# Expert-weight ring reduced from five slots to four in address order, with the ple-gate weights loaded into the projection weight buffer during the routing block

A Trainium2 kernel in raw Bass, reviewed for correctness before it was run.

## The reference

~~~python
import jax, jax.numpy as jnp
from jax import lax
import numpy as np
D_MODEL = 1024
BATCH = 1
SEQ = 512
DEPTH = 1
DEC_BATCH = 8
DEC_SEQ = 4
PAST_LEN = 4096
PAGE_SIZE = 128
HG_HEADS = 8
HG_DK = 128
HG_DV = 128
HG_WIDTH = HG_HEADS * HG_DK
HG_CHUNK = 64
SC_WIDTH = 1024
CONV_W = 3
N_GROUPS = 4
EXPERTS_PER_GROUP = 8
N_EXPERTS = N_GROUPS * EXPERTS_PER_GROUP
TOP_K = 2
D_EXPERT = 256
PLE_DIM = 256
EPS = 1e-6
IN_SIZES = (HG_WIDTH, HG_WIDTH, HG_WIDTH, HG_WIDTH, SC_WIDTH, SC_WIDTH, SC_WIDTH, D_MODEL, D_MODEL)
IN_COLS = 4 * HG_WIDTH + 3 * SC_WIDTH + 2 * D_MODEL
kernel_name = 'hgrn2_shortconv_hiermoe_ple_decode_step'
def rmsnorm(x, g):
    xf = x.astype(jnp.float32)
    r = lax.rsqrt(jnp.mean(xf * xf, axis=-1, keepdims=True) + EPS)
    return (xf * r).astype(x.dtype) * g
def hgrn_lower_bounds(lb_param):
    s = jax.nn.softmax(lb_param.astype(jnp.float32), axis=0)
    c = jnp.cumsum(s, axis=0)
    return c - c[0:1]
def hgrn2_scan(q, k, v, logf, s0):
    b, l = q.shape[0], q.shape[1]
    c = HG_CHUNK if l % HG_CHUNK == 0 else l
    n = l // c
    def to_chunks(t):
        return t.reshape(b, n, c, HG_HEADS, t.shape[-1]).transpose(1, 0, 3, 2, 4)
    qc, kc, vc, gc = to_chunks(q), to_chunks(k), to_chunks(v), to_chunks(logf)
    causal = jnp.tril(jnp.ones((c, c), dtype=bool))
    def step(s, inp):
        qi, ki, vi, gi = inp
        cum = jnp.cumsum(gi, axis=2)
        diff = cum[:, :, :, None, :] - cum[:, :, None, :, :]
        decay = jnp.exp(jnp.where(causal[:, :, None], diff, -jnp.inf))
        attn = jnp.sum(qi[:, :, :, None, :] * ki[:, :, None, :, :] * decay, axis=-1)
        o = (jnp.einsum('bhts,bhsv->bhtv', attn, vi)
             + jnp.einsum('bhtd,bhdv->bhtv', qi * jnp.exp(cum), s))
        last = cum[:, :, -1:, :]
        s_new = (jnp.exp(last[:, :, 0, :])[..., None] * s
                 + jnp.einsum('bhsd,bhsv->bhdv', ki * jnp.exp(last - cum), vi))
        return s_new, o
    s_fin, o = lax.scan(step, s0, (qc, kc, vc, gc))
    o = o.transpose(1, 0, 3, 2, 4).reshape(b, l, HG_HEADS, HG_DV)
    return o, s_fin
def hier_moe(h, w_rg, b_rg, w_re, b_re, w_gate, w_up, w_down):
    f32 = jnp.float32
    shp = h.shape
    t = h.reshape(-1, D_MODEL)
    n = t.shape[0]
    g_logits = (t @ w_rg).astype(f32) + b_rg.astype(f32)
    g_prob = jax.nn.softmax(g_logits, axis=-1)
    g_idx = jnp.argmax(g_logits, axis=-1)
    g_w = jnp.take_along_axis(g_prob, g_idx[:, None], axis=-1)
    e_logits = ((t @ w_re).astype(f32) + b_re.astype(f32)).reshape(n, N_GROUPS, EXPERTS_PER_GROUP)
    e_logits = jnp.take_along_axis(e_logits, g_idx[:, None, None], axis=1)[:, 0]
    e_prob = jax.nn.softmax(e_logits, axis=-1)
    top_p, top_i = lax.top_k(e_prob, TOP_K)
    top_p = top_p / jnp.sum(top_p, axis=-1, keepdims=True) * g_w
    within = jnp.sum(jax.nn.one_hot(top_i, EXPERTS_PER_GROUP, dtype=f32) * top_p[..., None], axis=1)
    combine = (jax.nn.one_hot(g_idx, N_GROUPS, dtype=f32)[:, :, None] * within[:, None, :])
    combine = combine.reshape(n, N_EXPERTS).astype(h.dtype)
    hid = jax.nn.silu(jnp.einsum('td,edf->tef', t, w_gate)) * jnp.einsum('td,edf->tef', t, w_up)
    out = jnp.einsum('tef,te,efd->td', hid, combine, w_down)
    return out.reshape(shp)
def trunk_layer(x, p, s_hg, conv_buf, lb, g_mix, w_in, g_hg_out, w_br_a, w_conv, w_br_b, w_out,
                g_ffn, w_rg, b_rg, w_re, b_re, w_gate, w_up, w_down, g_ple, w_ple_gate, w_ple_proj):
    f32 = jnp.float32
    bsz, l = x.shape[0], x.shape[1]
    h = rmsnorm(x, g_mix)
    proj = h @ w_in
    offs = np.cumsum(IN_SIZES)[:-1].tolist()
    q, fg, inp, og, cb, cc, ch, ga, gb = jnp.split(proj, offs, axis=-1)
    def heads(t):
        return t.reshape(bsz, l, HG_HEADS, -1).astype(f32)
    lbh = lb.reshape(HG_HEADS, HG_DK).astype(f32)
    fp = heads(fg)
    logf = jnp.logaddexp(jnp.log(lbh), jnp.log1p(-lbh) + jax.nn.log_sigmoid(fp))
    kf = (1.0 - lbh) * jax.nn.sigmoid(-fp)
    o, s_new = hgrn2_scan(jax.nn.silu(heads(q)), kf, heads(inp), logf, s_hg.astype(f32))
    o = rmsnorm(o, g_hg_out.reshape(HG_HEADS, HG_DV).astype(f32)).reshape(bsz, l, HG_WIDTH)
    o = (o * jax.nn.silu(og.astype(f32))).astype(x.dtype)
    y_a = o @ w_br_a
    u = cc * ch
    ext = jnp.concatenate([conv_buf.astype(u.dtype), u], axis=1)
    conv = sum(ext[:, j:j + l] * w_conv[j] for j in range(CONV_W))
    y_b = (cb * conv) @ w_br_b
    new_buf = ext[:, l:]
    x = x + (jax.nn.sigmoid(ga) * y_a + jax.nn.sigmoid(gb) * y_b) @ w_out
    x = x + hier_moe(rmsnorm(x, g_ffn), w_rg, b_rg, w_re, b_re, w_gate, w_up, w_down)
    x = x + jax.nn.sigmoid(rmsnorm(x, g_ple) @ w_ple_gate) * (p @ w_ple_proj)
    return x, s_new.astype(s_hg.dtype), new_buf
def run_trunk(x, p, s_hg, conv_buf, lbs, layer_params, g_final):
    hs, cs = [], []
    for li in range(DEPTH):
        x, s, c = trunk_layer(x, p[li], s_hg[li], conv_buf[li], lbs[li], *[w[li] for w in layer_params])
        hs.append(s)
        cs.append(c)
    return rmsnorm(x, g_final), jnp.stack(hs), jnp.stack(cs)
def setup_inputs(seed: int = 0) -> dict:
    key = jax.random.key(seed)
    ks = jax.random.split(key, 32)
    nrm = lambda k, shape, s=1.0: jax.random.normal(k, shape, jnp.float32) * s
    gain = lambda k, shape: 1.0 + 0.01 * jax.random.normal(k, shape, jnp.float32)
    return {
        'x_prompt': nrm(ks[0], (BATCH, SEQ, D_MODEL)),
        'x_sample': nrm(ks[1], (DEC_BATCH, DEC_SEQ, D_MODEL)),
        'state_hgrn': nrm(ks[2], (DEPTH, DEC_BATCH, HG_HEADS, HG_DK, HG_DV), 0.5),
        'state_conv': nrm(ks[3], (DEPTH, DEC_BATCH, CONV_W - 1, SC_WIDTH)),
        'p_prompt': nrm(ks[4], (DEPTH, BATCH, SEQ, PLE_DIM)),
        'p_sample': nrm(ks[5], (DEPTH, DEC_BATCH, DEC_SEQ, PLE_DIM)),
        'g_mix': gain(ks[6], (DEPTH, D_MODEL)),
        'w_in': nrm(ks[7], (DEPTH, D_MODEL, IN_COLS), D_MODEL ** -0.5),
        'hg_lower': nrm(ks[8], (DEPTH, HG_WIDTH)),
        'g_hg_out': gain(ks[9], (DEPTH, HG_WIDTH)),
        'w_br_a': nrm(ks[10], (DEPTH, HG_WIDTH, D_MODEL), HG_WIDTH ** -0.5),
        'w_conv': nrm(ks[11], (DEPTH, CONV_W, SC_WIDTH), CONV_W ** -0.5),
        'w_br_b': nrm(ks[12], (DEPTH, SC_WIDTH, D_MODEL), SC_WIDTH ** -0.5),
        'w_out': nrm(ks[13], (DEPTH, D_MODEL, D_MODEL), D_MODEL ** -0.5),
        'g_ffn': gain(ks[14], (DEPTH, D_MODEL)),
        'w_router_group': nrm(ks[15], (DEPTH, D_MODEL, N_GROUPS), D_MODEL ** -0.5),
        'b_router_group': nrm(ks[16], (DEPTH, N_GROUPS), 0.01),
        'w_router_expert': nrm(ks[17], (DEPTH, D_MODEL, N_EXPERTS), D_MODEL ** -0.5),
        'b_router_expert': nrm(ks[18], (DEPTH, N_EXPERTS), 0.01),
        'w_gate': nrm(ks[19], (DEPTH, N_EXPERTS, D_MODEL, D_EXPERT), D_MODEL ** -0.5),
        'w_up': nrm(ks[20], (DEPTH, N_EXPERTS, D_MODEL, D_EXPERT), D_MODEL ** -0.5),
        'w_down': nrm(ks[21], (DEPTH, N_EXPERTS, D_EXPERT, D_MODEL), D_EXPERT ** -0.5),
        'g_ple': gain(ks[22], (DEPTH, D_MODEL)),
        'w_ple_gate': nrm(ks[23], (DEPTH, D_MODEL, D_MODEL), D_MODEL ** -0.5),
        'w_ple_proj': nrm(ks[24], (DEPTH, PLE_DIM, D_MODEL), PLE_DIM ** -0.5),
        'g_final': gain(ks[25], (D_MODEL,)),
    }
def reference(x_prompt, x_sample, state_hgrn, state_conv, p_prompt, p_sample, g_mix, w_in, hg_lower,
              g_hg_out, w_br_a, w_conv, w_br_b, w_out, g_ffn, w_router_group, b_router_group,
              w_router_expert, b_router_expert, w_gate, w_up, w_down, g_ple, w_ple_gate, w_ple_proj,
              g_final):
    lbs = hgrn_lower_bounds(hg_lower)
    layer_params = (g_mix, w_in, g_hg_out, w_br_a, w_conv, w_br_b, w_out, g_ffn, w_router_group,
                    b_router_group, w_router_expert, b_router_expert, w_gate, w_up, w_down, g_ple,
                    w_ple_gate, w_ple_proj)
    bp = x_prompt.shape[0]
    s0 = jnp.zeros((DEPTH, bp, HG_HEADS, HG_DK, HG_DV), state_hgrn.dtype)
    c0 = jnp.zeros((DEPTH, bp, CONV_W - 1, SC_WIDTH), x_prompt.dtype)
    y_prompt, hgrn_prompt, conv_prompt = run_trunk(x_prompt, p_prompt, s0, c0, lbs, layer_params, g_final)
    y_sample, hgrn_sample, conv_sample = run_trunk(x_sample, p_sample, state_hgrn, state_conv, lbs,
                                                   layer_params, g_final)
    return (y_prompt, y_sample, hgrn_prompt, conv_prompt, hgrn_sample, conv_sample)
_drawn_inputs = setup_inputs
def setup_inputs(seed=0):
    import zlib
    import numpy as np
    out = dict(_drawn_inputs(seed))
    spreads = {}
    factors = {'g_hg_out': 21.247,
     'b_router_expert': 9.715,
     'g_ple': 64.0,
     'g_final': 31.052,
     'g_ffn': 5.115,
     'b_router_group': 8.0}
    for name, (base, spread) in spreads.items():
        noise = np.random.default_rng([zlib.crc32(name.encode()), seed]).standard_normal(out[name].shape)
        drawn = base * np.exp(spread * noise) if base else spread * noise
        out[name] = __import__('jax').numpy.asarray(drawn.astype(out[name].dtype))
    for name, factor in factors.items():
        out[name] = (out[name] * factor).astype(out[name].dtype)
    return out
~~~

## The kernel before

This version passed the check below.

Parts that the change does not touch are left out, as marked.

~~~python
from contextlib import ExitStack
import numpy as np
import concourse.bass as bass
from concourse import mybir
F32 = mybir.dt.float32
I32 = mybir.dt.int32
U32 = mybir.dt.uint32
U8 = mybir.dt.uint8
ALU = mybir.AluOpType
ACT = mybir.ActivationFunctionType
AX = mybir.AxisListType
P = 128
D = 1024
KT = D // P
TP = 512
NB, TB = 8, 4
TS = NB * TB
T = TP + TS
HF = T // 2
TOK = [128, 128, 128, 128, TS]
NT = len(TOK)
NH, DK = 8, 128
GH = 4
NC = TP // P
LEV = 7
NE, NG, EG = 32, 4, 8
DE = 256
PLE = 256
EPS = 1e-6
CAP = 64
RANKS = 640
UP = 64
FAR = 1 << 20
UW = 2 + TP + NB * (TB + 2)
COL = dict(q=0, fg=1024, v=2048, og=3072, cb=4096, cc=5120, ch=6144, ga=7168, gb=8192)
MIX = [("hT", KT * T), ("X", GH * T), ("cum", GH * T), ("Q", GH * T), ("V", NT * 512), ("Kl", GH * T),
# ... lines 37 to 78 left out
TILE_KINDS = {"xT", "fg", "q", "v", "cc", "ch", "cb", "stat", "og", "gb", "yb", "ga", "ya"}
# ... lines 80 to 85 left out
def layer(nc, a, o):
# ... lines 87 to 133 left out
    with ExitStack() as ctx:
        def sb(name, shape, dt=F32):
            return ctx.enter_context(nc.sbuf_tensor(name, shape, dt))
        def sem(name):
            return ctx.enter_context(nc.semaphore(name))
        W = sb("weights", [P, 2, KT, 512])
# ... lines 140 to 150 left out
        V = R["V"].rearrange("p (n d) -> p n d", n=NT)
        ktT = R["ktT"][:, 0:2048].rearrange("p (h c d) -> p h c d", h=GH, c=NC)
        ktTs = R["ktT"][:, 2048:2560].rearrange("p (h d) -> p h d", h=GH)
        U = R["U"].rearrange("p (j t) -> p j t", j=GH)
        squares1 = R["cum"].rearrange("p (j t) -> p j t", j=GH)
        SG = R["U"][:, 0:GH * T].rearrange("p (j t) -> p j t", j=GH)
        C, oT, m = (R[k].rearrange("p (k t) -> p k t", k=KT) for k in ("C", "oT", "m"))
        S = R["S"].rearrange("p (c d) -> p c d", c=NC)
# ... lines 159 to 173 left out
        rows = area(R["m@"] + 2 * D, P)[0:48, :]
        gain = sb("gain_cols", [P, 48])
        cst = sb("conv_hist", [P, KT, 16])
        ul = sb("conv_tail", [P, KT, 18])
        ss = sb("sum_sq", [P, NT])
        rs = sb("rstd", [P, NT])
        nw = sb("newton", [P, NT])
        half_r = sb("half_rstd", [P, NT])
        El = sb("exp_last", [P, GH, NC + NB])
        eps = sb("eps", [P, 2])
        tails = area(R["tmp@"], D)
        EB = [0, 6144, 17408, 30216]
        W_flat = W[:, :, :, :].rearrange("p s k n -> p (s k n)")
        eb = [area(EB[i], 6144) for i in (2, 3, 0, 1)] + [W_flat[:, 0:6144]]
        wg = [b[:, 0:2048].rearrange("p (k n) -> p k n", k=KT) for b in eb]
        wu = [b[:, 2048:4096].rearrange("p (k n) -> p k n", k=KT) for b in eb]
        wdn = [b[:, 4096:6144].rearrange("p (k n) -> p k n", k=2) for b in eb]
        assert EB[2] == EB[1] + 6144 + NT * D and EB[0] + 6144 == EB[1]
        assert EB[0] + 6144 <= R["Q@"] and EB[2] + 6144 <= R["U@"] and EB[3] == R["oT@"] and EB[3] + 4096 <= R["m@"]
        x1 = area(EB[1] + 6144, NT * D).rearrange("p (n d) -> p n d", n=NT)
        at = EB[2] + 6144
        h2T = area(at, D).rearrange("p (k t) -> p k t", k=KT)
        moved = area(at + D, 512)
        xgT = [area(at + i * 512, 512).rearrange("p (k t) -> p k t", k=KT) for i in range(2)]
        up = [area(at + D + i * DE, DE) for i in range(2)]
        hid = [area(at + D + 512 + i * DE, DE) for i in range(2)]
        assert at + D + 1024 <= R["C@"]
        pt = area(R["C@"], NT * PLE).rearrange("p (n d) -> p n d", n=NT)
        pT = area(R["C@"] + NT * PLE, 2 * T).rearrange("p (k t) -> p k t", k=2)
        at = R["C@"] + NT * PLE + 2 * T
        xg = [area(at, D), area(R["C@"], D)]
        hidT = [area(at + D + i * P, P).rearrange("p (k t) -> p k t", k=2) for i in range(2)]
        sg = [area(at + D + 2 * P + i * DE, DE) for i in range(2)]
        assert at + D + 2 * P + 2 * DE <= EB[3]
        at = R["S@"]
        gffn = area(at, D)
# ... lines 210 to 212 left out
        M = area(at, NT * NE).rearrange("p (t e) -> p t e", t=NT)
# ... lines 214 to 243 left out
        yk = [area(yk_at[2 * t], 2 * D).rearrange("p (k d) -> p k d", k=2) for t in range(NT)]
        h3T = [area(EB[3] + (4 + i) * D, D).rearrange("p (k t) -> p k t", k=KT) for i in range(2)]
        out3 = [area(EB[3] + (6 + i) * D, D) for i in range(2)]
        xgT_f = area(EB[3], D).rearrange("p (k t) -> p k t", k=KT)
        hidT_f = area(EB[3] + D, 2 * P).rearrange("p (k t) -> p k t", k=2)
        ps = ctx.enter_context(nc.psum_tensor("ps", [P, 8, 512], F32))
        h2_dram = nc.dram_tensor("h2_rows", [T, D], F32).ap()
        y_dram = nc.dram_tensor("expert_rows", [2 * T, D], F32).ap()
        tab_dram = nc.dram_tensor("route_table", [NE * RANKS, 4], I32).ap()
# ... lines 253 to 264 left out
        kt_ready, lev_ready, vb_ready = sem("kt_ready"), sem("lev_ready"), sem("vb_ready")
        a2p = sem("act_to_pe")
        p2d = sem("pool_to_dve")
        kl_zeroed = sem("kl_zeroed")
        s0_loaded = [sem(f"s0_loaded{i}") for i in range(2)]
        s0_out, s_out = [sem(f"s0_out{i}") for i in range(2)], sem("s_out")
        dve_state = sem("dve_state")
        x1_loaded, r_loaded = sem("x1_loaded"), sem("router_loaded")
        p_loaded, pt_ready, pt_copied, pp_ready = sem("ple_loaded"), sem("pT_ready"), sem("pT_copied"), sem("ple_proj_ready")
        pp_copied, gf_loaded = sem("ple_proj_copied"), sem("g_final_loaded")
        ple_w = sem("ple_gate_loaded")
        pp_loaded = sem("ple_proj_loaded")
        gu_loaded = [sem(f"gate_up_loaded{i}") for i in range(5)]
        dn_loaded = [sem(f"down_loaded{i}") for i in range(5)]
        tab_ready, tab_set = sem("empty_table_ready"), sem("table_set")
        tails_ready, tails_out = sem("tails_ready"), sem("tails_out")
        def waits_tile(eng, kind, x):
            n = tile_no[kind, x]
            eng.wait_ge(tile_ready[n % 2], n // 2 + 1)
            return 2 * (n % 2), tile_freed[n % 2]
        def after_tile(eng, kind, x):
            n = tile_no[kind, x]
            eng.wait_ge(tile_freed[n % 2], n // 2 + 1)
        def full(eng, key):
            b, i = bank_use[key]
            eng.wait_ge(bank_ready[b], i + 1)
# ... lines 291 to 298 left out
        def rstd(v, link, sums, r):
# ... lines 300 to 302 left out
            for _ in range(3):
                if r.shape[1] == 1:
                    link(v.tensor_scalar(u, sums, r, r, ALU.mult, ALU.mult))
                else:
                    link(v.tensor_tensor(u, r, r, ALU.mult))
                    link(v.tensor_tensor(u, u, sums, ALU.mult))
                link(v.scalar_tensor_tensor(r, u, 1.5, r, ALU.add, ALU.mult))
        def squares_of(x):
            return SG[:, (0, 1, 2, 0)[x], :] if x < 4 else squares1[:, x % 2, :]
        def halves(b):
            return ps[:, b:b + 2, 0:HF]
# ... lines 314 to 325 left out
                return Ql.rearrange("p h (b i) -> p (h b) i", i=hs)
            return Ql[:, :, 0:256].rearrange("p h (b i) -> p h b i", i=hs)
        def at_half(t, c):
            u = UP * c if TOK[t] <= UP else 0
            return slice(u, u + TOK[t])
        def ple_proj(pe, t, b):
            for k in range(2):
                for c in range(2):
                    ins = nc.tensor.matmul(ps[at_half(t, c), b + c, :], pT[:, k, tok(t)], wpp[:, k, 512 * c:512 * c + 512],
                                           start=(k == 0), stop=(k == 1))
            ins.then_inc(pp_ready, 1)
        def load_gate_up(sp, e):
            sp.dma_start(wg[e % 5], a["w_gate"][0, e].rearrange("(p k) n -> p k n", k=KT)).then_inc(gu_loaded[e % 5], 16)
            sp.dma_start(wu[e % 5], a["w_up"][0, e].rearrange("(p k) n -> p k n", k=KT)).then_inc(gu_loaded[e % 5], 16)
        def load_down(sp, e):
            sp.dma_start(wdn[e % 5], a["w_down"][0, e].rearrange("(k p) n -> p k n", p=P)).then_inc(dn_loaded[e % 5], 16)
        with nc.Block() as block:
            @block.sync
            def _(sp):
                for t in range(NT):
                    src = a["x_prompt"][0, t * P:t * P + P, :] if t < 4 else a["x_sample"].rearrange("b t d -> (b t) d")
                    sp.dma_start(xt[0:TOK[t], t, :], src).then_inc(x_loaded[t], 16)
                n_chunk = [0]
                def load_chunk():
                    c = n_chunk[0]
                    n_chunk[0] += 1
                    if c >= 2:
                        last = last_tile[c - 2]
# ... lines 354 to 361 left out
                sp.dma_start(tab_dram.rearrange("(p r) c -> p (r c)", p=P), tab0).then_inc(tab_set, 16)
                first_use = {c: min(i for i, e in enumerate(ev) if chunk_of.get(e) == c) for c in range(wo_chunk)}
                for i, (kind, x) in enumerate(ev):
                    if n_chunk[0] < len(chunks) and first_use.get(n_chunk[0] - 1, len(ev)) == i:
                        load_chunk()
                    if (kind, x) == ("ga", 0):
# ... lines 368 to 372 left out
                        for t in range(NT):
                            src = a["x_prompt"][0, t * P:t * P + P, :] if t < 4 else a["x_sample"].rearrange("b t d -> (b t) d")
                            sp.dma_start(x1[0:TOK[t], t, :], src).then_inc(x1_loaded, 16)
                        with nc.allow_non_contiguous_dma(reason="router weights"):
# ... lines 377 to 386 left out
                        sp.dma_start(S0[:, s], a["state_hgrn"][0, :, h].rearrange("b k v -> k b v")).then_inc(s0_loaded[s], 16)
                    if kind == "stB":
                        h, s = x, x % 2
                        sp.wait_ge(dve_state, 2 * h + 1)
                        sp.dma_start(o["hgrn_prompt"][0, 0, h], S[:, NC - 1, :]).then_inc(s_out, 16)
                        sp.wait_ge(dve_state, 2 * h + 2)
                        sp.dma_start(o["hgrn_sample"][0, :, h].rearrange("b k v -> k b v"), S0[:, s]).then_inc(s0_out[s], 16)
                    if kind == "cvout":
                        sp.wait_ge(tails_ready, 1)
                        sp.dma_start(o["conv_prompt"][0, 0], tails[0:2, :]).then_inc(tails_out, 16)
                        sp.dma_start(o["conv_sample"][0].rearrange("b j c -> (b j) c"), tails[2:18, :]).then_inc(tails_out, 16)
                    if (kind, x) == ("og", 4):
                        load_gate_up(sp, 0)
                        load_down(sp, 0)
                    if (kind, x) == ("ya", 0):
                        n = tile_no["stat", 7]
                        sp.wait_ge(tile_ready[n % 2], n // 2 + 1)
                        load_gate_up(sp, 3)
                        load_down(sp, 3)
                n = tile_no["ga", 7]
                sp.wait_ge(tile_ready[n % 2], n // 2 + 1)
                load_gate_up(sp, 2)
                load_down(sp, 2)
                while n_chunk[0] < len(chunks):
                    load_chunk()
                sp.wait_ge(tails_out, 32)
            @block.gpsimd
            def _(pool):
                nc.gpsimd.memset(A, 0.0).then_inc(pool_set, 1)
                nc.gpsimd.memset(tab0, FAR).then_inc(pool_step, 1)
                pool.wait_ge(pool_step, 1)
                nc.gpsimd.memset(tab0.rearrange("p (r c) -> p r c", c=4)[:, :, 2:4], 0).then_inc(tab_ready, 1)
                for kind, x in ev:
                    if kind == "lev":
                        g, l = x
                        if l:
                            full(pool, ("sc", (g, l - 1), 3))
                        else:
                            for h in range(GH):
                                full(pool, ("kT", g, h))
                            full(pool, ("kTs", g))
                        v = lvl(Kl, l)
                        v = v[:, :, 1, :] if len(v.shape) == 4 else v[:, :, :, 1, :]
                        nc.gpsimd.memset(v, 0.0).then_inc(kl_zeroed, 1)
            @block.scalar
            def _(act):
# ... lines 433 to 454 left out
                for kind, x in ev:
# ... lines 456 to 466 left out
                    elif kind == "v":
# ... lines 468 to 472 left out
                        if TOK[t] <= UP:
                            link(nc.scalar.activation(V[0:TOK[t], t, 0:256], ps[0:TOK[t], b, 0:256], ACT.Copy))
                            nc.scalar.activation(V[0:TOK[t], t, 256:512], ps[UP:UP + TOK[t], b, 0:256], ACT.Copy).then_inc(freed, 1)
                        else:
                            nc.scalar.activation(V[0:TOK[t], t, :], ps[0:TOK[t], b, :], ACT.Copy).then_inc(freed, 1)
# ... lines 478 to 550 left out
            def _(dve):
# ... lines 552 to 572 left out
                for kind, x in ev:
# ... lines 574 to 648 left out
                    elif kind == "lev":
# ... lines 650 to 662 left out
                        dve.wait_ge(kl_zeroed, LEV * g + l + 1)
                        v.tensor_tensor(one(k4), mid, one(c4), ALU.subtract).then_inc(d2a, 1)
                        from_act()
                        v.tensor_tensor(q4, q4, two(Q4), ALU.mult).then_inc(lev_ready, 1)
                        from_act()
                        v.tensor_tensor(one(k4), one(k4), one(x4), ALU.mult).then_inc(lev_ready, 1)
                    elif kind == "sc":
                        g, l = x
# ... lines 671 to 786 left out
            def _(pe):
# ... lines 788 to 804 left out
                for kind, x in ev:
# ... lines 806 to 897 left out
                    elif kind == "stB":
# ... lines 899 to 918 left out
                        for i in range(2):
                            b = empty(("si", x, i))
                            mm(ps[:, b, :], ktTs[0:TS, h, :], Vb[0:TS, 4 * i:4 * i + 4, :].rearrange("p b d -> p (b d)"),
                               start=True, stop=True).then_inc(bank_ready[b], 1)
                    elif kind == "stat":
                        from_dve()
                        for s in range(2):
                            ins = mm(ps[:, b + s, 0:HF], ones[:, :], squares_of(x)[:, s * HF:s * HF + HF], start=True, stop=True)
                        ins.then_inc(tile_ready[n % 2], 1)
                    elif kind == "pT":
# ... lines 929 to 941 left out
                            ins = tr(ps[0:18, 6 + k // 4, (k % 4) * P:(k % 4) * P + P], ul[:, k, :], ident[:, :])
                        ins.then_inc(rows_ready, 1)
        x1_ready, r_ready, h2_ready = sem("x1_ready"), sem("rstd_ready"), sem("h2_ready")
        h2_out = [sem(f"h2_out{i}") for i in range(2)]
        wo_ready, h2t_ready, h2t_copied, lg_ready = sem("wo_ready"), sem("h2t_ready"), sem("h2t_copied"), sem("logits_ready")
        exp_asked, exp_done, m_ready, rank_ready = sem("exp_asked"), sem("exp_done"), sem("chosen_ready"), sem("rank_ready")
        rec_ready, rec_out, tab_in = sem("rec_ready"), sem("rec_out"), sem("table_loaded")
        step2 = {k: sem(f"{k}_step2") for k in ("act", "dve")}
        xg_zero = sem("token_rows_zeroed")
        with nc.Block() as block:
            @block.sync
            def _(sp):
                load_gate_up(sp, 1)
                for t in range(NT):
                    if t == NT - 1:
                        sp.wait_ge(wo_ready, NT)
                        load_down(sp, 1)
                        load_gate_up(sp, 4)
                        load_down(sp, 4)
                    sp.wait_ge(h2_ready, t + 1)
                    sp.dma_start(h2_dram[tok(t), :], h2[t % 2][0:TOK[t], :]).then_inc(h2_out[t % 2], 16)
                sp.wait_ge(rec_out, 16 * 2 * NT)
                sp.dma_start(tb[0:CAP], tab_dram.rearrange("(e r) c -> r e c", r=RANKS)[0:CAP]).then_inc(tab_in, 16)
                sp.wait_ge(h2_out[0], 48)
                sp.wait_ge(h2_out[1], 32)
                sp.wait_ge(tab_in, 16)
                sp.wait_ge(tab_set, 16)
            @block.gpsimd
            def _(pool):
                for i in range(2):
                    nc.gpsimd.memset(xg[i], 0.0).then_inc(xg_zero, 1)
# ... lines 973 to 984 left out
            def _(pe):
                mm, tr = nc.tensor.matmul, nc.tensor.transpose
                c0, c1 = wo_chunk, wo_chunk + 1
                def project(t, cols):
                    n, b = TOK[t], 2 * (t % 2)
# ... lines 990 to 1012 left out
                def rank(t):
                    n = TOK[t]
                    pe.wait_ge(m_ready, t + 1)
                    for u in range(t):
                        mm(ps[0:n, 7, 0:NE], ones[:, 0:n], M[:, u, :], start=(u == 0), stop=False)
                    mm(ps[0:n, 7, 0:NE], tri[0:n, 0:n], M[0:n, t, :], start=(t == 0), stop=True).then_inc(rank_ready, 1)
                for s, c in enumerate((c0, c1)):
                    pe.wait_ge(w_loaded[c % 2], 16 * (c // 2 + 1))
# ... lines 1021 to 1071 left out
            def _(dve):
# ... lines 1073 to 1102 left out
                def choose(t):
                    n = TOK[t]
                    dve.wait_ge(lg_ready, t + 1)
                    L = lg[0:n, :]
# ... lines 1107 to 1150 left out
                link(v.tensor_reduce(rf[:, 15:16], ps[:, 5, 0:NE], AX.X, ALU.max))
                link(v.tensor_scalar(flag, rf[0:1, 15:16], float(CAP), None, ALU.is_gt))
        gathered = [sem(f"gathered{i}") for i in range(2)]
        g_idx, s_idx = sem("gather_index"), sem("scatter_index")
        t_ready, t_cp_a, t_cp_v = sem("xg_transposed"), sem("xgT_copied_act"), sem("xgT_copied_dve")
        gu_ready, tanh_done, hid_ready = sem("gate_up_ready"), sem("tanh_done"), sem("hid_ready")
        up_copied = sem("up_copied")
        ht_ready, ht_copied, dn_ready = sem("hidT_ready"), sem("hidT_copied"), sem("down_ready")
        yo_a, yo_v = sem("rows_copied_act"), sem("rows_copied_dve")
        y_out = [sem(f"expert_rows_out{i}") for i in range(2)]
        vstep = sem("expert_dve_step")
        pp_half = sem("ple_proj_half_copied")
        PPB = (0, 2, 6, 6, 6)
        over = nc.values_load(flag, min_val=0, max_val=1)
        y_in = [sem(f"expert_rows_in{t}") for t in range(NT)]
        def keep_proj(act, t):
            act.wait_ge(pp_ready, t + 1)
            nc.scalar.activation(ppr[t][0:TOK[t], 0:512], ps[at_half(t, 0), PPB[t], :], ACT.Copy).then_inc(pp_half, 1)
            act.wait_ge(pp_half, t + 1)
            nc.scalar.activation(ppr[t][0:TOK[t], 512:1024], ps[at_half(t, 1), PPB[t] + 1, :], ACT.Copy).then_inc(pp_copied, 1)
        def load_rows(sp, t, landed):
            rows = y_dram.rearrange("(k t) d -> t k d", k=2)[tok(t)]
            sp.dma_start(yk[t][0:TOK[t]], rows).then_inc(landed, 16)
        with nc.Block() as block:
            @block.sync
            def _(sp):
                for e in range(NE - 5):
                    sp.wait_ge(gu_ready, e + 1)
                    load_gate_up(sp, e + 5)
                    if e:
                        sp.wait_ge(dn_ready, e)
                        load_down(sp, e + 4)
                sp.wait_ge(dn_ready, NE - 5)
                load_down(sp, NE - 1)
                sp.wait_ge(gu_ready, NE - 4)
                sp.dma_start(wpp, a["w_ple_proj"][0].rearrange("(k p) n -> p k n", p=P)).then_inc(pp_loaded, 16)
                sp.dma_start(gfin, a["g_final"].unsqueeze(0).to_broadcast([P, D])).then_inc(gf_loaded, 16)
                sp.wait_ge(dn_ready, NE - 2)
                for c in range(2):
                    sp.dma_start(W[:, (wo_chunk + c) % 2], a["w_ple_gate"][0][:, 512 * c:512 * c + 512].rearrange("(k p) n -> p k n", p=P)).then_inc(ple_w, 16)
                for s in range(2):
                    sp.wait_ge(y_out[s], 16 * (NE // 2))
                for t in range(NT):
                    load_rows(sp, t, y_in[t])
            @block.gpsimd
            def _(pool):
                zero, bound = pool.to_reg(0), pool.alloc_register("bound")
                def gather(e):
                    s = e % 2
                    if e >= 2:
                        pool.wait_ge(t_ready, e - 1)
                    pool.reg_add(bound, zero, T - 1)
                    nc.gpsimd.indirect_dma_start(out=xg[s][0:CAP], out_offset=None, in_=h2_dram,
                                                 in_offset=bass.IndirectOffsetOnAxis(ap=tb[0:CAP, e, 0:1], axis=0),
                                                 bounds_check=bound, oob_is_err=False).then_inc(gathered[s], 16)
                def scatter(e):
# ... lines 1207 to 1209 left out
                    pool.reg_add(bound, zero, 2 * T - 1)
                    nc.gpsimd.indirect_dma_start(out=y_dram, out_offset=bass.IndirectOffsetOnAxis(ap=tb[0:CAP, e, 1:2], axis=0),
                                                 in_=yo[s][0:CAP], in_offset=None,
                                                 bounds_check=bound, oob_is_err=False).then_inc(y_out[s], 16)
                for e in range(3):
# ... lines 1215 to 1220 left out
            def _(pe):
                mm, tr = nc.tensor.matmul, nc.tensor.transpose
                def turn(e):
                    s = e % 2
                    pe.wait_ge(gathered[s], 16 * (e // 2 + 1))
                    if e:
                        pe.wait_ge(t_cp_a, e)
                        pe.wait_ge(t_cp_v, e)
                    for k in range(KT):
                        r = CAP if k else P
                        ins = tr(ps[:, k // 4, (k % 4) * P:(k % 4) * P + r], xg[s][0:r, k * P:k * P + P], ident[0:r, 0:r])
                    ins.then_inc(t_ready, 1)
                def gate_up(e):
                    s = e % 2
                    pe.wait_ge(gu_loaded[e % 5], 32 * (e // 5 + 1))
                    pe.wait_ge(t_cp_a, e + 1)
                    pe.wait_ge(t_cp_v, e + 1)
                    if e >= 2:
                        pe.wait_ge(hid_ready, e - 1)
                    for k in range(KT):
                        for u, w in enumerate((wg, wu)):
                            ins = mm(ps[u * UP:u * UP + CAP, 2 + s, 0:DE], xgT[s][:, k, :], w[e % 5][:, k, :],
                                     start=(k == 0), stop=(k == KT - 1))
                    ins.then_inc(gu_ready, 1)
                def down(e):
                    s = e % 2
                    pe.wait_ge(dn_loaded[e % 5], 16 * (e // 5 + 1))
                    pe.wait_ge(ht_copied, e + 1)
                    if e:
                        pe.wait_ge(yo_a, e)
                        pe.wait_ge(yo_v, e)
                    for k in range(2):
                        for c in range(2):
                            ins = mm(ps[c * UP:c * UP + CAP, 4 + c, :], hidT[s][:, k, :], wdn[e % 5][:, k, 512 * c:512 * c + 512],
                                     start=(k == 0), stop=(k == 1))
                    ins.then_inc(dn_ready, 1)
                turn(0)
                turn(1)
                gate_up(0)
                for e in range(NE):
                    pe.wait_ge(hid_ready, e + 1)
                    for k in range(2):
                        r = CAP if k else P
                        ins = tr(ps[:, 6, k * P:k * P + r], hid[e % 2][0:r, k * P:k * P + P], ident[0:r, 0:r])
                    ins.then_inc(ht_ready, 1)
                    if e + 1 < NE:
# ... lines 1267 to 1274 left out
            def _(act):
                def copy_t(e):
                    s = e % 2
                    act.wait_ge(t_ready, e + 1)
                    if e >= 2:
                        act.wait_ge(gu_ready, e - 1)
                    nc.scalar.activation(xgT[s][:, 0:4, :], ps[:, 0, :].rearrange("p (k t) -> p k t", k=4)[:, :, 0:CAP],
                                         ACT.Copy).then_inc(t_cp_a, 1)
                def gate(e):
                    s = e % 2
                    act.wait_ge(gu_ready, e + 1)
                    if e >= 2:
                        act.wait_ge(hid_ready, e - 1)
                    nc.scalar.activation(sg[s][0:CAP], ps[0:CAP, 2 + s, 0:DE], ACT.Tanh, scale=0.5).then_inc(tanh_done, 1)
                    nc.scalar.activation(up[s][0:CAP], ps[UP:UP + CAP, 2 + s, 0:DE], ACT.Copy).then_inc(up_copied, 1)
                def rows_out(e):
                    s = e % 2
                    act.wait_ge(dn_ready, e + 1)
                    if e >= 2:
                        act.wait_ge(y_out[s], 16 * (e // 2))
                    nc.scalar.activation(yo[s][0:CAP, 0:512], ps[0:CAP, 4, :], ACT.Copy).then_inc(yo_a, 1)
                copy_t(0)
                copy_t(1)
# ... lines 1298 to 1307 left out
            def _(dve):
                v = nc.vector
                def copy_t(e):
                    s = e % 2
                    dve.wait_ge(t_ready, e + 1)
                    if e >= 2:
                        dve.wait_ge(gu_ready, e - 1)
                    v.tensor_copy(xgT[s][:, 4:8, :], ps[:, 1, :].rearrange("p (k t) -> p k t", k=4)[:, :, 0:CAP]).then_inc(t_cp_v, 1)
                def gate(e):
                    s = e % 2
                    dve.wait_ge(tanh_done, e + 1)
                    v.tensor_scalar(sg[s][0:CAP], sg[s][0:CAP], 0.5, 0.5, ALU.mult, ALU.add).then_inc(vstep, 1)
                    dve.wait_ge(vstep, 2 * e + 1)
                    v.tensor_tensor(sg[s][0:CAP], sg[s][0:CAP], ps[0:CAP, 2 + s, 0:DE], ALU.mult).then_inc(vstep, 1)
                    dve.wait_ge(vstep, 2 * e + 2)
                    dve.wait_ge(up_copied, e + 1)
                    if e >= 2:
                        dve.wait_ge(ht_ready, e - 1)
                    v.scalar_tensor_tensor(hid[s][0:CAP], sg[s][0:CAP], tb[0:CAP, e:e + 1, 2].bitcast(F32),
                                           up[s][0:CAP], ALU.mult, ALU.mult).then_inc(hid_ready, 1)
                def rows_out(e):
                    s = e % 2
                    dve.wait_ge(dn_ready, e + 1)
                    if e >= 2:
                        dve.wait_ge(y_out[s], 16 * (e // 2))
                    v.tensor_copy(yo[s][0:CAP, 512:1024], ps[UP:UP + CAP, 5, :]).then_inc(yo_v, 1)
                copy_t(0)
                copy_t(1)
                gate(0)
                for e in range(NE):
                    dve.wait_ge(ht_ready, e + 1)
                    if e >= 2:
                        dve.wait_ge(dn_ready, e - 1)
                    v.tensor_copy(hidT[e % 2], ps[:, 6, 0:DE].rearrange("p (k t) -> p k t", k=2)[:, :, 0:CAP]).then_inc(ht_copied, 1)
                    if e + 1 < NE:
                        gate(e + 1)
                    if e + 2 < NE:
                        copy_t(e + 2)
                    rows_out(e)
        f_w, f_tab, f_xg, f_y, f_rows = (sem("more_" + n) for n in ("weights", "table", "gathered", "stored", "rows_in"))
        f_t, f_tc, f_gu, f_tanh, f_hid, f_ht, f_hc, f_dn, f_yo, f_v = (sem("more_" + n) for n in (
            "transposed", "copied", "gate_up", "tanh", "hid", "hidT", "hidT_copied", "down", "rows", "dve_step"))
        BLOCKS = (T - CAP + P - 1) // P
        with nc.If(over > 0):
            with nc.Block() as block:
                @block.sync
                def _(sp):
                    def blocks(e):
                        for b in range(BLOCKS):
                            if not (isinstance(e, int) and b == 0):
                                sp.wait_ge(f_y, 16 * BLOCKS * e + 16 * b)
                            if b == 0:
                                one = bass.ds(e, 1)
                                sp.dma_start(wg[0], a["w_gate"][0][one].rearrange("e (p k) n -> p (e k) n", k=KT)).then_inc(f_w, 16)
                                sp.dma_start(wu[0], a["w_up"][0][one].rearrange("e (p k) n -> p (e k) n", k=KT)).then_inc(f_w, 16)
                                sp.dma_start(wdn[0], a["w_down"][0][one].rearrange("e (k p) n -> p (e k) n", p=P)).then_inc(f_w, 16)
                                sp.wait_ge(f_w, 48 * e + 48)
                            sp.dma_start(ftab, tab_dram[bass.ds(RANKS * e + P * b + CAP, P), :]).then_inc(f_tab, 16)
                    for t in range(NT):
                        sp.wait_ge(y_in[t], 16)
                    blocks(0)
                    with sp.Fori(1, NE) as e:
                        blocks(e)
                    sp.wait_ge(f_y, 16 * BLOCKS * NE)
                    for t in range(NT):
                        load_rows(sp, t, f_rows)
                    sp.wait_ge(f_rows, 16 * NT)
                @block.gpsimd
# ... lines 1376 to 1387 left out
                                                     oob_is_err=False).then_inc(f_y, 16)
                @block.tensor
                def _(pe):
                    mm, tr = nc.tensor.matmul, nc.tensor.transpose
                    with pe.Fori(0, NE * BLOCKS) as j:
                        pe.wait_ge(f_xg, 16 * j + 16)
                        for k in range(KT):
                            ins = tr(ps[:, k // 4, (k % 4) * P:(k % 4) * P + P], xg[0][:, k * P:k * P + P], ident[:, :])
                        ins.then_inc(f_t, 1)
                        pe.wait_ge(f_tc, j + 1)
                        for k in range(KT):
                            for u, w in enumerate((wg, wu)):
                                ins = mm(ps[:, 2 + u, 0:DE], xgT_f[:, k, :], w[0][:, k, :], start=(k == 0), stop=(k == KT - 1))
                        ins.then_inc(f_gu, 1)
                        pe.wait_ge(f_hid, j + 1)
                        for k in range(2):
                            ins = tr(ps[:, 6, k * P:k * P + P], hid[0][:, k * P:k * P + P], ident[:, :])
                        ins.then_inc(f_ht, 1)
                        pe.wait_ge(f_hc, j + 1)
                        for k in range(2):
                            for c in range(2):
                                ins = mm(ps[:, 4 + c, :], hidT_f[:, k, :], wdn[0][:, k, 512 * c:512 * c + 512],
                                         start=(k == 0), stop=(k == 1))
                        ins.then_inc(f_dn, 1)
                @block.scalar
                def _(act):
                    with act.Fori(0, NE * BLOCKS) as j:
                        act.wait_ge(f_gu, j + 1)
                        nc.scalar.activation(sg[0], ps[:, 2, 0:DE], ACT.Tanh, scale=0.5).then_inc(f_tanh, 1)
                @block.vector
                def _(dve):
                    v = nc.vector
                    with dve.Fori(0, NE * BLOCKS) as j:
                        dve.wait_ge(f_t, j + 1)
                        v.tensor_copy(xgT_f, ps[:, 0:2, :].rearrange("p s (k t) -> p (s k) t", k=4)).then_inc(f_tc, 1)
                        dve.wait_ge(f_tanh, j + 1)
                        v.tensor_scalar(sg[0], sg[0], 0.5, 0.5, ALU.mult, ALU.add).then_inc(f_v, 1)
                        dve.wait_ge(f_v, 2 * j + 1)
                        v.tensor_tensor(sg[0], sg[0], ps[:, 2, 0:DE], ALU.mult).then_inc(f_v, 1)
                        dve.wait_ge(f_v, 2 * j + 2)
                        v.scalar_tensor_tensor(hid[0], sg[0], ftab[:, 2:3].bitcast(F32), ps[:, 3, 0:DE], ALU.mult,
                                               ALU.mult).then_inc(f_hid, 1)
                        dve.wait_ge(f_ht, j + 1)
                        v.tensor_copy(hidT_f, ps[:, 6, 0:DE].rearrange("p (k t) -> p k t", k=2)).then_inc(f_hc, 1)
                        dve.wait_ge(f_dn, j + 1)
                        v.tensor_copy(yo[0].rearrange("p (s d) -> p s d", s=2), ps[:, 4:6, :]).then_inc(f_yo, 1)
# ... lines 1434 to 1439 left out
        with nc.Block() as block:
# ... lines 1441 to 1450 left out
            def _(pe):
# ... lines 1452 to 1461 left out
                turn(0)
                pe.wait_ge(ple_w, 32)
                for t in range(NT):
                    n, b = TOK[t], 2 + 2 * (t % 2)
# ... lines 1466 to 1552 left out
_INS = ['x_prompt', 'x_sample', 'state_hgrn', 'state_conv', 'p_prompt', 'p_sample', 'g_mix', 'w_in', 'hg_lower',
# ... lines 1554 to 1556 left out
_OUTS = [("y_prompt", (1, TP, D)), ("y_sample", (NB, TB, D)), ("hgrn_prompt", (1, 1, NH, DK, DK)),
         ("conv_prompt", (1, 1, 2, D)), ("hgrn_sample", (1, NB, NH, DK, DK)), ("conv_sample", (1, NB, 2, D))]
def constants():
# ... lines 1560 to 1562 left out
    for l in range(LEV):
# ... lines 1564 to 1566 left out
        lmask[:, l] = np.tile(late, (1, NC))
# ... lines 1568 to 1575 left out
def kernel(**inputs):
# ... lines 1577 to 1584 left out
    for name, x in arrays.items():
        ins[name[3:]] = nc.dram_tensor(name, x.shape, mybir.dt.from_np(x.dtype), kind="ExternalInput").ap()
    for name, shape in _OUTS:
        outs[name] = nc.dram_tensor(f"out_{name}", shape, F32, kind="ExternalOutput").ap()
# ... lines 1589 to 1592 left out
~~~

## The change

The change keeps expert weights in four slots at the addresses in `EB`, with expert `e` in slot `e % 4`, and no longer borrows the buffer `W` as a fifth slot. `W` is then free once the output projection has finished, so both halves of `w_ple_gate` are fetched there before the expert loop instead of near its end. The early prefetches, the refill loop and the overflow path are renumbered so that each load goes to an area that is already free at that point.

~~~diff
--- before.py
+++ after.py
@@ -182,13 +182,11 @@
         El = sb("exp_last", [P, GH, NC + NB])
         eps = sb("eps", [P, 2])
         tails = area(R["tmp@"], D)
         EB = [0, 6144, 17408, 30216]
-        W_flat = W[:, :, :, :].rearrange("p s k n -> p (s k n)")
-        eb = [area(EB[i], 6144) for i in (2, 3, 0, 1)] + [W_flat[:, 0:6144]]
-        wg = [b[:, 0:2048].rearrange("p (k n) -> p k n", k=KT) for b in eb]
-        wu = [b[:, 2048:4096].rearrange("p (k n) -> p k n", k=KT) for b in eb]
-        wdn = [b[:, 4096:6144].rearrange("p (k n) -> p k n", k=2) for b in eb]
+        wg = [area(b, 2048).rearrange("p (k n) -> p k n", k=KT) for b in EB]
+        wu = [area(b + 2048, 2048).rearrange("p (k n) -> p k n", k=KT) for b in EB]
+        wdn = [area(b + 4096, 2048).rearrange("p (k n) -> p k n", k=2) for b in EB]
         assert EB[2] == EB[1] + 6144 + NT * D and EB[0] + 6144 == EB[1]
         assert EB[0] + 6144 <= R["Q@"] and EB[2] + 6144 <= R["U@"] and EB[3] == R["oT@"] and EB[3] + 4096 <= R["m@"]
         x1 = area(EB[1] + 6144, NT * D).rearrange("p (n d) -> p n d", n=NT)
         at = EB[2] + 6144
@@ -273,10 +271,10 @@
         p_loaded, pt_ready, pt_copied, pp_ready = sem("ple_loaded"), sem("pT_ready"), sem("pT_copied"), sem("ple_proj_ready")
         pp_copied, gf_loaded = sem("ple_proj_copied"), sem("g_final_loaded")
         ple_w = sem("ple_gate_loaded")
         pp_loaded = sem("ple_proj_loaded")
-        gu_loaded = [sem(f"gate_up_loaded{i}") for i in range(5)]
-        dn_loaded = [sem(f"down_loaded{i}") for i in range(5)]
+        gu_loaded = [sem(f"gate_up_loaded{i}") for i in range(4)]
+        dn_loaded = [sem(f"down_loaded{i}") for i in range(4)]
         tab_ready, tab_set = sem("empty_table_ready"), sem("table_set")
         tails_ready, tails_out = sem("tails_ready"), sem("tails_out")
         def waits_tile(eng, kind, x):
             n = tile_no[kind, x]
@@ -334,12 +332,12 @@
                     ins = nc.tensor.matmul(ps[at_half(t, c), b + c, :], pT[:, k, tok(t)], wpp[:, k, 512 * c:512 * c + 512],
                                            start=(k == 0), stop=(k == 1))
             ins.then_inc(pp_ready, 1)
         def load_gate_up(sp, e):
-            sp.dma_start(wg[e % 5], a["w_gate"][0, e].rearrange("(p k) n -> p k n", k=KT)).then_inc(gu_loaded[e % 5], 16)
-            sp.dma_start(wu[e % 5], a["w_up"][0, e].rearrange("(p k) n -> p k n", k=KT)).then_inc(gu_loaded[e % 5], 16)
+            sp.dma_start(wg[e % 4], a["w_gate"][0, e].rearrange("(p k) n -> p k n", k=KT)).then_inc(gu_loaded[e % 4], 16)
+            sp.dma_start(wu[e % 4], a["w_up"][0, e].rearrange("(p k) n -> p k n", k=KT)).then_inc(gu_loaded[e % 4], 16)
         def load_down(sp, e):
-            sp.dma_start(wdn[e % 5], a["w_down"][0, e].rearrange("(k p) n -> p k n", p=P)).then_inc(dn_loaded[e % 5], 16)
+            sp.dma_start(wdn[e % 4], a["w_down"][0, e].rearrange("(k p) n -> p k n", p=P)).then_inc(dn_loaded[e % 4], 16)
         with nc.Block() as block:
             @block.sync
             def _(sp):
                 for t in range(NT):
@@ -395,19 +393,19 @@
                         sp.wait_ge(tails_ready, 1)
                         sp.dma_start(o["conv_prompt"][0, 0], tails[0:2, :]).then_inc(tails_out, 16)
                         sp.dma_start(o["conv_sample"][0].rearrange("b j c -> (b j) c"), tails[2:18, :]).then_inc(tails_out, 16)
                     if (kind, x) == ("og", 4):
-                        load_gate_up(sp, 0)
-                        load_down(sp, 0)
+                        load_gate_up(sp, 2)
+                        load_down(sp, 2)
                     if (kind, x) == ("ya", 0):
                         n = tile_no["stat", 7]
                         sp.wait_ge(tile_ready[n % 2], n // 2 + 1)
-                        load_gate_up(sp, 3)
-                        load_down(sp, 3)
+                        load_gate_up(sp, 1)
+                        load_down(sp, 1)
                 n = tile_no["ga", 7]
                 sp.wait_ge(tile_ready[n % 2], n // 2 + 1)
-                load_gate_up(sp, 2)
-                load_down(sp, 2)
+                load_gate_up(sp, 0)
+                load_down(sp, 0)
                 while n_chunk[0] < len(chunks):
                     load_chunk()
                 sp.wait_ge(tails_out, 32)
             @block.gpsimd
@@ -950,15 +948,15 @@
         xg_zero = sem("token_rows_zeroed")
         with nc.Block() as block:
             @block.sync
             def _(sp):
-                load_gate_up(sp, 1)
+                load_gate_up(sp, 3)
                 for t in range(NT):
                     if t == NT - 1:
                         sp.wait_ge(wo_ready, NT)
-                        load_down(sp, 1)
-                        load_gate_up(sp, 4)
-                        load_down(sp, 4)
+                        load_down(sp, 3)
+                    for c in range(2) if t == NT - 1 else ():
+                        sp.dma_start(W[:, (wo_chunk + c) % 2], a["w_ple_gate"][0][:, 512 * c:512 * c + 512].rearrange("(k p) n -> p k n", p=P)).then_inc(ple_w, 16)
                     sp.wait_ge(h2_ready, t + 1)
                     sp.dma_start(h2_dram[tok(t), :], h2[t % 2][0:TOK[t], :]).then_inc(h2_out[t % 2], 16)
                 sp.wait_ge(rec_out, 16 * 2 * NT)
                 sp.dma_start(tb[0:CAP], tab_dram.rearrange("(e r) c -> r e c", r=RANKS)[0:CAP]).then_inc(tab_in, 16)
@@ -1173,22 +1171,20 @@
             sp.dma_start(yk[t][0:TOK[t]], rows).then_inc(landed, 16)
         with nc.Block() as block:
             @block.sync
             def _(sp):
-                for e in range(NE - 5):
+                for e in range(NE - 4):
                     sp.wait_ge(gu_ready, e + 1)
-                    load_gate_up(sp, e + 5)
+                    load_gate_up(sp, e + 4)
                     if e:
                         sp.wait_ge(dn_ready, e)
-                        load_down(sp, e + 4)
-                sp.wait_ge(dn_ready, NE - 5)
+                        load_down(sp, e + 3)
+                sp.wait_ge(dn_ready, NE - 4)
                 load_down(sp, NE - 1)
-                sp.wait_ge(gu_ready, NE - 4)
+                sp.wait_ge(gu_ready, NE - 3)
                 sp.dma_start(wpp, a["w_ple_proj"][0].rearrange("(k p) n -> p k n", p=P)).then_inc(pp_loaded, 16)
                 sp.dma_start(gfin, a["g_final"].unsqueeze(0).to_broadcast([P, D])).then_inc(gf_loaded, 16)
-                sp.wait_ge(dn_ready, NE - 2)
-                for c in range(2):
-                    sp.dma_start(W[:, (wo_chunk + c) % 2], a["w_ple_gate"][0][:, 512 * c:512 * c + 512].rearrange("(k p) n -> p k n", p=P)).then_inc(ple_w, 16)
+                sp.wait_ge(ple_w, 32)
                 for s in range(2):
                     sp.wait_ge(y_out[s], 16 * (NE // 2))
                 for t in range(NT):
                     load_rows(sp, t, y_in[t])
@@ -1231,28 +1227,28 @@
                         ins = tr(ps[:, k // 4, (k % 4) * P:(k % 4) * P + r], xg[s][0:r, k * P:k * P + P], ident[0:r, 0:r])
                     ins.then_inc(t_ready, 1)
                 def gate_up(e):
                     s = e % 2
-                    pe.wait_ge(gu_loaded[e % 5], 32 * (e // 5 + 1))
+                    pe.wait_ge(gu_loaded[e % 4], 32 * (e // 4 + 1))
                     pe.wait_ge(t_cp_a, e + 1)
                     pe.wait_ge(t_cp_v, e + 1)
                     if e >= 2:
                         pe.wait_ge(hid_ready, e - 1)
                     for k in range(KT):
                         for u, w in enumerate((wg, wu)):
-                            ins = mm(ps[u * UP:u * UP + CAP, 2 + s, 0:DE], xgT[s][:, k, :], w[e % 5][:, k, :],
+                            ins = mm(ps[u * UP:u * UP + CAP, 2 + s, 0:DE], xgT[s][:, k, :], w[e % 4][:, k, :],
                                      start=(k == 0), stop=(k == KT - 1))
                     ins.then_inc(gu_ready, 1)
                 def down(e):
                     s = e % 2
-                    pe.wait_ge(dn_loaded[e % 5], 16 * (e // 5 + 1))
+                    pe.wait_ge(dn_loaded[e % 4], 16 * (e // 4 + 1))
                     pe.wait_ge(ht_copied, e + 1)
                     if e:
                         pe.wait_ge(yo_a, e)
                         pe.wait_ge(yo_v, e)
                     for k in range(2):
                         for c in range(2):
-                            ins = mm(ps[c * UP:c * UP + CAP, 4 + c, :], hidT[s][:, k, :], wdn[e % 5][:, k, 512 * c:512 * c + 512],
+                            ins = mm(ps[c * UP:c * UP + CAP, 4 + c, :], hidT[s][:, k, :], wdn[e % 4][:, k, 512 * c:512 * c + 512],
                                      start=(k == 0), stop=(k == 1))
                     ins.then_inc(dn_ready, 1)
                 turn(0)
                 turn(1)
@@ -1357,11 +1353,11 @@
                             if not (isinstance(e, int) and b == 0):
                                 sp.wait_ge(f_y, 16 * BLOCKS * e + 16 * b)
                             if b == 0:
                                 one = bass.ds(e, 1)
-                                sp.dma_start(wg[0], a["w_gate"][0][one].rearrange("e (p k) n -> p (e k) n", k=KT)).then_inc(f_w, 16)
-                                sp.dma_start(wu[0], a["w_up"][0][one].rearrange("e (p k) n -> p (e k) n", k=KT)).then_inc(f_w, 16)
-                                sp.dma_start(wdn[0], a["w_down"][0][one].rearrange("e (k p) n -> p (e k) n", p=P)).then_inc(f_w, 16)
+                                sp.dma_start(wg[2], a["w_gate"][0][one].rearrange("e (p k) n -> p (e k) n", k=KT)).then_inc(f_w, 16)
+                                sp.dma_start(wu[2], a["w_up"][0][one].rearrange("e (p k) n -> p (e k) n", k=KT)).then_inc(f_w, 16)
+                                sp.dma_start(wdn[2], a["w_down"][0][one].rearrange("e (k p) n -> p (e k) n", p=P)).then_inc(f_w, 16)
                                 sp.wait_ge(f_w, 48 * e + 48)
                             sp.dma_start(ftab, tab_dram[bass.ds(RANKS * e + P * b + CAP, P), :]).then_inc(f_tab, 16)
                     for t in range(NT):
                         sp.wait_ge(y_in[t], 16)
@@ -1396,18 +1392,18 @@
                         ins.then_inc(f_t, 1)
                         pe.wait_ge(f_tc, j + 1)
                         for k in range(KT):
                             for u, w in enumerate((wg, wu)):
-                                ins = mm(ps[:, 2 + u, 0:DE], xgT_f[:, k, :], w[0][:, k, :], start=(k == 0), stop=(k == KT - 1))
+                                ins = mm(ps[:, 2 + u, 0:DE], xgT_f[:, k, :], w[2][:, k, :], start=(k == 0), stop=(k == KT - 1))
                         ins.then_inc(f_gu, 1)
                         pe.wait_ge(f_hid, j + 1)
                         for k in range(2):
                             ins = tr(ps[:, 6, k * P:k * P + P], hid[0][:, k * P:k * P + P], ident[:, :])
                         ins.then_inc(f_ht, 1)
                         pe.wait_ge(f_hc, j + 1)
                         for k in range(2):
                             for c in range(2):
-                                ins = mm(ps[:, 4 + c, :], hidT_f[:, k, :], wdn[0][:, k, 512 * c:512 * c + 512],
+                                ins = mm(ps[:, 4 + c, :], hidT_f[:, k, :], wdn[2][:, k, 512 * c:512 * c + 512],
                                          start=(k == 0), stop=(k == 1))
                         ins.then_inc(f_dn, 1)
                 @block.scalar
                 def _(act):
~~~

## The check

The check is the build for the chip, then a run in the instruction-level simulator with its race detector on. The run must end, and the outputs must be finite and agree with the reference within bounds. The ways it can end:

A. it passes
B. a data race: two accesses to the same memory (SBUF, PSUM or DRAM) that nothing orders, a PSUM bank conflict among them
C. a semaphore race: a wait that different increments can meet, or an increment or clear that is not ordered with a wait and can change what the wait sees
D. deadlock or hang: instructions wait on each other for ever, whether the build finds the cycle, the simulator stops, or the run times out
E. NaN or inf turns up in an output or on the way
F. wrong values: finite, but they differ from the reference by more than the check allows
G. a read of memory that was never written or still holds another tile's data, or an access out of bounds
H. the build refuses the kernel: no space, an operand or instruction that the hardware rules do not allow, or a check of the builder such as low-precision accumulation
I. the chip stops the program with an error

## The review, before the run

**Early loads against phase-one data (greatest risk).** The old list was `eb = EB[2], EB[3], EB[0], EB[1], W`, and the new order is `EB[0..3]`.
- At `("og", 4)`, expert 0 used to go to EB[2]; now expert 2 goes to EB[2].
- At `("ya", 0)`, expert 3 used to go to EB[1]; now expert 1 goes to EB[1].
- After `ga 7`, expert 2 used to go to EB[0]; now expert 0 goes to EB[0].
- In the routing block, expert 1 used to go to EB[3]; now expert 3 goes to EB[3]. Its down part still waits for `wo_ready, NT`.

Every physical area is therefore written at the same point, behind the same wait, as in the version that passed. Experts 0 to 3 each get one gate/up load and one down load.

**Refill loop.**
- `load_gate_up(sp, e + 4)` follows `gu_ready >= e + 1`, so expert `e` has left that slot's gate/up part.
- `load_down(sp, e + 3)` follows `dn_ready >= e`, so expert `e - 1`, which has the same residue mod 4, is done.
- With `e` in 0..27, gate/up covers 4..31 and down covers 4..30. `load_down(sp, NE - 1)` follows `dn_ready >= 28`, when expert 27 has left slot 3.

**Counts.** Each slot sees eight experts. `gu_loaded` reaches 256 against a largest wait of `32 * 8`, and `dn_loaded` reaches 128 against `16 * 8`. A slot's next increments start only after PE has consumed the previous load, so no partial sum can meet a wait early. `y_out` already reached 256 before the change, so that value is not new.

**Deadlock.** PE runs `gate_up(e+1)` before `down(e)`. `down(e)` needs a load issued in SP trip `e - 3`, and `gate_up(e+1)` needs one from trip `e - 3`. SP never waits for work that needs a load it has yet to issue.

**`wpp` and `gfin`.** Their definitions are not shown. The old wait, `gu_ready >= 28`, matches EB[0], whose last gate/up user was expert 27. The new wait, `gu_ready >= 29`, matches expert 28, now the last user of EB[0]. The 2048 + 1024 columns fit in the 4096 gate/up columns. They cannot have been in the down part, because the old code did not wait for `down(27)` there either.

**`W` and `ple_w`.** The two loads now follow `wo_ready >= NT` in program order on SP. The old code wrote `W_flat[:, 0:6144]` after the same wait: slot 0 and half of slot 1. The new loads also cover the last 2048 columns of slot 1. The count closes after the final projection, and PE matmuls complete in order, so those columns should be free too. No expert slot uses `W` any more. The consumer waits `pe.wait_ge(ple_w, 32)`, which needs both loads complete.

**Removed `dn_ready, NE - 2` wait.** It protected the fifth slot in `W`, which no longer exists. The `yk` loads remain behind both `y_out` waits, and the scatters they count follow every down projection.

**Overflow path.** `wg[0]`, `wu[0]` and `wdn[0]` were EB[2]; `wg[2]`, `wu[2]` and `wdn[2]` are EB[2]. DMA and matmuls are changed together. The first load follows all the `y_in` waits.

**Shapes, space and numerics.** `area(b, 2048)` and its two offsets reproduce the old slices of a 6144-column slot. Two semaphores fewer are allocated and SBUF use is unchanged. Matmul operands, accumulation flags and PSUM banks are untouched.

**Least trusted place.** The `ple_w` loads into `W` deserve the least trust, because the body that raises `wo_ready` is not shown and the tail of slot 1 is overwritten earlier than before. The hidden placement of `wpp`, `gfin` and `ppr` comes next; the old wait constants fit the derived layout.

A 89%, B 4%, C 1%, D 1%, E 0.5%, F 2%, G 1%, H 1%, I 0.5%
Forecast: A.

## The result

The version passed the check. It also gave the right result on a Trainium2 chip.

## Which parts matter

Each of these was run through the same check:

- the change without its part at lines 338 to 409 (from `sp.dma_start(wg[e % 5], a["w_gate"][0, e].rearrange("(p k) n -> p k n"`) of the kernel before: was refused by the build ("IndexError: list index out of range /   line 1585, in kernel: layer(nc, ins, outs) /   line 1173, in layer: @block.sync")
- the change without its part at lines 1177 to 1242 (from `for e in range(NE - 5):`) of the kernel before: was refused by the build ("IndexError: list index out of range /   line 1587, in kernel: layer(nc, ins, outs) /   line 1218, in layer: @block.tensor")
- the change without its part at lines 1361 to 1409 (from `sp.dma_start(wg[0], a["w_gate"][0][one].rearrange("e (p k) n -> p (e k`) of the kernel before: passed the check

## Why

**Early prefetches.** The old list was `eb = [area(EB[i], 6144) for i in (2, 3, 0, 1)] + [W_flat[:, 0:6144]]`. The new one is `area(b, 2048)` and its two offsets `for b in EB`. The prefetched experts were renumbered with it:
- the `("og", 4)` load still goes to EB[2], now as expert 2;
- the load behind `tile_no["stat", 7]` still goes to EB[1], now as expert 1;
- the load behind `tile_no["ga", 7]` still goes to EB[0], now as expert 0;
- the routing block still loads EB[3], now as expert 3, with its down part behind `sp.wait_ge(wo_ready, NT)`.

Each area keeps the place and wait of the version that passed. Leaving `load_gate_up(sp, 0)` at `("og", 4)` would have written EB[0] ahead of the `ga 7` wait. That slip is not run as a working build.

**Refill loop.** `load_gate_up(sp, e + 4)` stands behind `sp.wait_ge(gu_ready, e + 1)`, so expert `e` is done with the slot's gate and up parts. `load_down(sp, e + 3)` stands behind `sp.wait_ge(dn_ready, e)`, so expert `e - 1`, which has the same residue mod 4, is done with the down part. Over `e` = 0..27, gate/up covers experts 4..31 and down covers 4..30. `load_down(sp, NE - 1)` follows `dn_ready` at 28, when expert 27 has left slot 3.

Each slot serves eight experts. `gu_loaded` ends at 256 against a largest wait of `32 * 8`, and `dn_loaded` ends at 128 against `16 * 8`. With the old `e + 5` distance and four slots, the load in trip `e` would target the slot of expert `e + 1`, and expert 4 would never be loaded. Not run.

**`W` and `ple_w`.** No expert slot lies in `W` any more. Its two new loads follow the `wo_ready` wait in SP program order, and the consumer holds `pe.wait_ge(ple_w, 32)`, the full sum of both. The old code wrote 6144 of the 8192 columns of `W` behind the same wait. For the last 2048 columns, the pass with the race detector on is the evidence.

**`wpp` and `gfin`.** The wait moved from `NE - 4` to `NE - 3`. That fits a home in EB[0], whose last gate/up user was expert 27 and is now expert 28. Keeping 28 would still not have left expert 28's reads unordered with these loads: SP has just passed `sp.wait_ge(dn_ready, NE - 4)`, and PE runs `gate_up(28)` before the `down(27)` which that wait counts. The placement is inferred from the wait constants, and keeping 28 is not run.

**The runs with a part left out.** Two were refused with "list index out of range".
- With the load helpers still on `e % 5`, the first refill asks for expert 4 and so for index 4 of a four-entry list.
- With the expert loop still on `e % 5`, the PE code asks for `gu_loaded[4]`.

These show that the parts must agree. They say nothing about the prefetch order, because the build stopped first.

Without the overflow part, the version passed. The `nc.If(over > 0)` block then loads and reads `wg[0]`, now EB[0], consistently. If `gfin` lies in EB[0], an executed branch would overwrite it before its later use. The pass therefore suggests that the branch was not taken on these inputs, but no run shows the value of `over`. That part's need, and the overflow path itself, stay unsettled.

## On a chip

The version also gave the right result on a Trainium2 chip, so a simulator pass is not the only evidence. By the Trainium skill's page "DMA: Bandwidth & Descriptors", a DMA count below the full one does not tell which bytes have landed; the code waits for full sums such as `32 * (e // 4 + 1)` and `pe.wait_ge(ple_w, 32)`. Nothing shown tells whether the overflow branch ran on the chip.

## The review in hindsight

The forecast was right. The deciding step was to map old and new expert numbers to physical areas: "Every physical area is therefore written at the same point, behind the same wait". The second was to recount the refill distances and the `NE - 3` wait against the last user of EB[0].

There are two small flaws. "Matmul operands, accumulation flags and PSUM banks are untouched" is too wide, since the weight operand of an expert moved from `w[e % 5]` to `w[e % 4]` and hence, for most experts, to another address.

On the overflow path the review checked that the area is still EB[2], that "DMA and matmuls are changed together" and that the first load follows the `y_in` waits. It did not ask whether `nc.If(over > 0)` would be entered. Nor did it join this to its own finding that `wpp` and `gfin` fit EB[0], which would explain why the path should move to `wg[2]`. The run without that part passed, so a pass says little about this block.

## What to carry to other kernels

When a ring of buffers loses a slot, list for each physical area which trip writes it and behind which wait, before and after. Then recount the prefetch distance, the semaphore totals and every later wait tied to a slot's last user. Where several places share a modulus, leaving one unchanged can stop the build before any ordering is tested, so such a refusal does not test the ordering. A pass with a part of a conditional block left out does not prove that the block is right or that it ran.
